# A change to a kernel

A Trainium2 kernel in Tile. Each change is traced through the code before it is run; then its result is given, and at the end why.

## The inputs

From the reference program:

~~~python
D_MODEL = 1024
BATCH = 1
SEQ = 1024
DEPTH = 1
MEM_LEN = 256
EPS = 1e-6
GM_WIDTH = D_MODEL
GM_CHUNK = 128
GM_GROUP_CH = 128
GM_GROUPS = GM_WIDTH // GM_GROUP_CH
S5_WIDTH = D_MODEL // 2
S5_GROUP_CH = 16
S5_GROUPS = S5_WIDTH // S5_GROUP_CH
S5_STATE = 64
CA_HEADS = 4
CA_HEAD_DIM = D_MODEL // CA_HEADS
FFN_HIDDEN = ((8 * D_MODEL + 3 * 256 - 1) // (3 * 256)) * 256
IN_COLS = 2 * GM_WIDTH + S5_WIDTH + 2 * D_MODEL
SPLIT_POINTS = (2 * GM_WIDTH, 2 * GM_WIDTH + S5_WIDTH, 2 * GM_WIDTH + S5_WIDTH + D_MODEL)
kernel_name = 'hybrid_gmlp_s5_memxattn_block'
~~~

The reference program's inputs, by name, type and shape:

~~~text
x: float32 [1, 1024, 1024]
mem: float32 [1, 256, 1024]
g_mix_pre: float32 [1, 1024]
w_in: float32 [1, 1024, 4608]
gm_ln_g: float32 [1, 1024]
gm_ln_b: float32 [1, 1024]
gm_w_s: float32 [1, 8, 128, 128]
gm_b_s: float32 [1, 8, 128]
s5_lam_re: float32 [1, 32, 64]
s5_lam_im: float32 [1, 32, 64]
s5_log_step: float32 [1, 32]
s5_b_re: float32 [1, 32, 64, 16]
s5_b_im: float32 [1, 32, 64, 16]
s5_c_re: float32 [1, 32, 16, 64]
s5_c_im: float32 [1, 32, 16, 64]
s5_d: float32 [1, 32, 16]
s5_w_glu: float32 [1, 512, 512]
w_br_gm: float32 [1, 1024, 1024]
w_br_s5: float32 [1, 512, 1024]
w_mix_out: float32 [1, 1024, 1024]
g_mix_post: float32 [1, 1024]
g_ca_pre: float32 [1, 1024]
g_mem: float32 [1, 1024]
ca_w_q: float32 [1, 1024, 1024]
ca_w_kv: float32 [1, 1024, 2048]
ca_w_o: float32 [1, 1024, 1024]
g_ca_post: float32 [1, 1024]
g_ffn_pre: float32 [1, 1024]
ffn_w_gu: float32 [1, 1024, 5632]
ffn_w_down: float32 [1, 2816, 1024]
g_ffn_post: float32 [1, 1024]
~~~

## The kernel

This version passes the check below. Parts that the changes do not touch are left out, as marked.

~~~python
import math
from contextlib import ExitStack
import concourse.bass as bass
import concourse.tile as tile
from concourse import mybir
from concourse._compat import with_exitstack
from concourse.masks import make_identity
F = mybir.dt.float32
R = mybir.dt.float32r
BF = mybir.dt.bfloat16
I32 = mybir.dt.int32
AF = mybir.ActivationFunctionType
ALU = mybir.AluOpType
AX = mybir.AxisListType
P = 128
D = 1024
SEQ = 1024
MEM = 256
EPS = 1e-6
NG = 32
NST = 64
CH = 16
HID = 2816
NACT = 38
NWS = 8
NRAW = 3
LOOK = 3
NCL = 4
NTAIL = 6
SIDES = ("A11", "S1", "S2", "S4", "A12", "S3", "A22")
MAGIC = 12582912.0
class Builder:
    def __init__(self, ctx, tc, ins):
        self.tc, self.nc, self.ins = tc, tc.nc, ins
        self.cp = ctx.enter_context(tc.tile_pool(name="cp", bufs=1))
        self.act = ctx.enter_context(tc.tile_pool(name="act", bufs=NACT))
        self.wr = ctx.enter_context(tc.tile_pool(name="wr", bufs=NRAW))
        self.ws = ctx.enter_context(tc.tile_pool(name="ws", bufs=NWS))
        self.pp = ctx.enter_context(tc.tile_pool(name="pp", bufs=8, space=bass.MemoryType.PSUM))
        self.dr = ctx.enter_context(tc.tile_pool(name="dr", bufs=1, space=bass.MemoryType.DRAM))
        self.jk = ctx.enter_context(tc.tile_pool(name="jk", bufs=2))
        self.stp = ctx.enter_context(tc.tile_pool(name="stp", bufs=8))
        self.now = 0
        self.queue = []
        self.plan = []
        self.nd = self.nsp = self.cur = 0
        self.live = 0
        self.raws, self.pairs = {}, {}
    def slot(self, dt=F):
        return self.act.tile([P, 1024], dt, name="act", tag="act")
    def bank(self):
        return self.pp.tile([P, 512], F, name="ps", tag="ps")
    def bg(self, gen, delay=1):
        self.queue.append([self.now + delay, gen])
    def sub(self):
        self.now += 1
        for q in list(self.queue):
            if q[0] <= self.now:
                n = next(q[1], None)
                if n is None:
                    self.queue.remove(q)
                else:
                    q[0] = self.now + n
        self.pump()
    def drain(self):
        while self.queue:
            self.sub()
    def pump(self, n=1):
        while n and self.nsp < len(self.plan) and self.live < NWS - 1 and self.nsp < self.cur + LOOK:
            self.split()
            n -= 1
    def load(self):
        while self.nd < len(self.plan) and self.nd < self.nsp + NRAW:
            src, shape = self.plan[self.nd][1:]
            t = self.wr.tile([P, 1024], F, name="wr", tag="wr")
            v = t if len(shape) == 1 else t.rearrange("p (k c) -> p k c", k=shape[0])
            self.nc.sync.dma_start(v, src)
            self.raws[self.nd] = t
            self.nd += 1
    def split(self):
        self.load()
        t = self.raws.pop(self.nsp)
        hi = self.ws.tile([P, 1024], R, name="ws", tag="ws")
        lo = self.ws.tile([P, 1024], R, name="ws", tag="ws")
        self.nc.scalar.copy(hi, t)
        self.nc.vector.tensor_tensor(out=lo, in0=t, in1=hi.bitcast(F), op=ALU.subtract)
        shape = self.plan[self.nsp][2]
# ... lines 88 to 92 left out
        self.load()
    def get(self, key):
        assert self.plan[self.cur][0] == key, (self.plan[self.cur][0], key)
        while self.nsp <= self.cur:
            assert self.live < NWS - 1
            self.split()
        self.cur += 1
        return self.pairs.pop(self.cur - 1)
    def rel(self):
        self.live -= 2
    def rsqrt_ops(self, y, v, t):
        yield lambda: self.ts(y.bitcast(I32), v.bitcast(I32), -0.5, ALU.mult, 1597463007.0, ALU.add)
        for _ in range(3):
            yield lambda: self.stt(t, y, -0.5, y, ALU.mult, ALU.mult)
            yield lambda: self.tt(t, t, v, ALU.mult)
            yield lambda: self.stt(y, t, 1.5, y, ALU.add, ALU.mult)
    def tt(self, out, a, b, op):
        self.nc.vector.tensor_tensor(out=out, in0=a, in1=b, op=op)
    def stt(self, out, a, s, b, op0, op1):
        self.nc.vector.scalar_tensor_tensor(out=out, in0=a, scalar=s, in1=b, op0=op0, op1=op1)
    def ts(self, out, a, s1, op0, s2=None, op1=None):
        if s2 is None:
            self.nc.vector.tensor_scalar(out=out, in0=a, scalar1=s1, scalar2=None, op0=op0)
        else:
            self.nc.vector.tensor_scalar(out=out, in0=a, scalar1=s1, scalar2=s2, op0=op0, op1=op1)
    def round(self, out, x, f):
        self.ts(out, x, f, ALU.mult, MAGIC, ALU.add)
        self.ts(out, out, -MAGIC, ALU.add)
# ... lines 121 to 175 left out
    def s5_params_a(self):
# ... lines 177 to 187 left out
        self.dT = self.cp.tile([CH, NG], F, name="dT", tag="dT")
# ... lines 189 to 208 left out
        tmp = self.pq[:, 576:704].rearrange("p (d g) -> p d g", d=4)
# ... lines 210 to 235 left out
        self.al, self.be = c(17), c(18)
# ... lines 237 to 245 left out
    def norm1(self, cs, sn, a, b):
        self.tt(a, cs, cs, ALU.mult)
        self.tt(b, sn, sn, ALU.mult)
        self.tt(a, a, b, ALU.add)
        self.ts(a, a, -0.5, ALU.mult, 1.5, ALU.add)
        self.tt(cs, cs, a, ALU.mult)
        self.tt(sn, sn, a, ALU.mult)
# ... lines 253 to 264 left out
        tmp = self.pq[:, 576:832].rearrange("p (i g) -> p i g", i=8)
# ... lines 266 to 330 left out
        al, be = (e.unsqueeze(2).to_broadcast([P, NG, CH]) for e in (self.al, self.be))
# ... lines 332 to 344 left out
    def s5_a(self, b):
        g = slice(4 * b, 4 * b + 4)
        S = self.s5s[b] = {}
# ... lines 348 to 377 left out
        uu = S["u"] = self.slot()
# ... lines 379 to 409 left out
        uu, bs = S["u"], S["bs"]
# ... lines 411 to 424 left out
        p1, p2 = self.bank(), self.bank()
# ... lines 426 to 444 left out
    def s5_d(self, b):
        nc, S = self.nc, self.s5s.pop(b)
        uu, cc = S["u"], S["cc"]
        py = self.bank()
# ... lines 449 to 460 left out
        yield 1
    def mm(self, ps, a, b, start, stop, more=False):
        self.nc.tensor.matmul(ps, a, b, start=start, stop=stop, skip_group_check=more)
    def mm3(self, ps, a, b, first, last, more=False):
        self.mm(ps, a[0], b[0], first, False, more)
        self.mm(ps, a[0], b[1], False, False, more)
        self.mm(ps, a[1], b[0], False, last, more)
    def put(self, dst, src):
        self.nc.scalar.copy(dst[0], src)
        self.nc.vector.tensor_tensor(out=dst[1], in0=src, in1=dst[0].bitcast(F), op=ALU.subtract)
    def put_scaled(self, dst, src, col):
        self.nc.scalar.mul(dst[0], src, col)
        self.stt(dst[1], src, col, dst[0].bitcast(F), ALU.mult, ALU.subtract)
    def pair(self):
        return self.slot(R), self.slot(R)
    def tblock(self, ps, w, c, xs, n=8, every=2):
        for k in range(n):
            self.mm3(ps, (w[0][:, k, c:c + 128], w[1][:, k, c:c + 128]), xs(k), k == 0, k == n - 1)
            if k % every == every - 1:
                self.sub()
    def nblock(self, pss, w, k0, xs, last):
        for t, ps in enumerate(pss):
            for kk in range(2):
                self.mm3(ps, xs(k0 + kk, t), (w[0][:, kk], w[1][:, kk]), k0 + kk == 0, last and kk == 1)
            self.sub()
    def rms_ops(self, st, n):
        v, y, t = st[:, 8:8 + n], st[:, 16:16 + n], st[:, 24:24 + n]
        yield lambda: self.ts(v, st[:, 0:n], 1.0 / D, ALU.mult, EPS, ALU.add)
        yield from self.rsqrt_ops(y, v, t)
    def rms(self, st, n):
        for f in self.rms_ops(st, n):
            f()
        return st[:, 16:16 + n]
    def rms_slow(self, st, n, k=4):
        for j, f in enumerate(self.rms_ops(st, n)):
            f()
            if j % k == k - 1:
                yield 1
    def newst(self):
        return self.stp.tile([P, 64], F, name="st", tag="st")
    def square(self, src, col, n=1024):
        j = self.jk.tile([P, 1024], BF, name="jk", tag="jk", bufs=1)
        self.nc.scalar.activation(out=j[:, 0:n], in_=src, func=AF.Square, accum_out=col)
    def bcast(self, src):
        t = self.slot()
        self.nc.sync.dma_start(t, src.partition_broadcast(P))
        return t
    def turn(self, xs, gi, dst, ks=range(8)):
        for k in ks:
            ps = self.bank()
            for t, x in enumerate(xs):
                self.nc.tensor.transpose(ps[:, t * 128:t * 128 + 128], x[:, k * 128:k * 128 + 128], self.ident)
            self.put_scaled(dst(k), ps[:, 0:128 * len(xs)], self.gc[:, gi * 8 + k:gi * 8 + k + 1])
            yield 1
    def halves(self):
        return [[None] * 4, [None] * 4]
    def hv(self, tt, half, k, new=False):
        if tt[half][k // 2] is None:
            assert new
            tt[half][k // 2] = self.pair()
        o = (k % 2) * 512
        return tuple(x[:, o:o + 512] for x in tt[half][k // 2])
    def consts(self):
        nc, i = self.nc, self.ins
        self.ident = self.cp.tile([P, P], F, name="ident", tag="ident")
        make_identity(nc, self.ident)
        g = self.cp.tile([32, P], F, name="grow", tag="grow")
        for j, n in enumerate(("g_mix_pre", "g_ca_pre", "g_ffn_pre", "g_mem")):
            nc.sync.dma_start(g[8 * j:8 * j + 8], i[n][0].rearrange("(k p) -> k p", p=P))
        self.gc = self.cp.tile([P, 32], F, name="gc", tag="gc")
        ps = self.bank()
        nc.tensor.transpose(ps[:, 0:32], g, self.ident[0:32, 0:32])
        nc.vector.tensor_copy(self.gc, ps[:, 0:32])
    def make_plan(self):
        i, pl = self.ins, self.plan
        T = lambda key, w, c, n=128: pl.append((key, w[:, c:c + n].rearrange("(k p) c -> p k c", p=P), (w.shape[0] // P, n)))
        N = lambda key, w, c, kp: pl.append((key, w[256 * kp:256 * kp + 256, c:c + 512].rearrange("(k p) c -> p k c", p=P), (2, 512)))
        kv, wi = i["ca_w_kv"][0], i["w_in"][0]
        for m in range(8):
            T(("k", m), kv, m * 128)
        for cb in range(2):
            for kp in range(4):
                N(("kv", cb, kp), kv, 1024 + cb * 512, kp)
        for kp in range(4):
            N(("s5", kp), wi, 2048, kp)
# ... lines 546 to 552 left out
        for m in range(4):
            T(("bs", m), i["w_br_s5"][0], m * 256, 256)
        for cb in range(2):
            for kp in range(4):
                N(("v", cb, kp), wi, 1024 + cb * 512, kp)
        for m in range(2, 8):
            T(("u", m), wi, m * 128)
        for m in range(8):
            T(("a", m), i["w_br_gm"][0], m * 128)
        for n in ("w_mix_out", "q", "ca_w_o"):
            for half in range(2):
                if n == "q":
                    for m in range(8):
                        T((n, half, m), i["ca_w_q"][0], m * 128)
                    continue
                for cb in range(2):
                    for kp in range(4):
                        N((n, half, cb, kp), i[n][0], cb * 512, kp)
        gu = i["ffn_w_gu"][0]
        for m in tuple(range(NCL)) * 2:
            T(("g", m), gu, m * 128)
            T(("uu", m), gu, HID + m * 128)
    def start(self):
        nc, i = self.nc, self.ins
        mem, x = i["mem"][0], i["x"][0]
        self.kvd = self.dr.tile([4, P, 1024], F, name="kvd", tag="kvd")
        ms = [self.slot() for _ in range(2)]
        for t, m in enumerate(ms):
            nc.sync.dma_start(m, mem[t * 128:t * 128 + 128])
        self.consts()
        self.load()
        xs = [self.slot() for _ in range(8)]
        lx = lambda half: [nc.sync.dma_start(xs[t], x[t * 128:t * 128 + 128]) for t in range(4 * half, 4 * half + 4)]
        lx(0)
        st = self.newst()
        for t, m in enumerate(ms):
            self.square(m, st[:, t:t + 1])
        self.pump()
        r = self.rms(st, 2)
        nc.scalar.mul(ms[0], ms[0], r[:, 0:1])
        self.ts(ms[1], ms[1], r[:, 1:2], ALU.mult)
        self.pump()
        mt = [self.pair(), self.pair()]
        mv = lambda k: tuple(s[:, (k % 4) * 256:(k % 4) * 256 + 256] for s in mt[k // 4])
        for _ in self.turn(ms, 3, mv):
            pass
        ms = None
        self.hT = [self.pair() for _ in range(8)]
        hs = self.hs = lambda half: lambda k: tuple(s[:, half * 512:half * 512 + 512] for s in self.hT[k])
        def xgen():
            for half in range(2):
                st = self.newst()
                for t in range(4):
                    self.square(xs[4 * half + t], st[:, t:t + 1])
                    yield 1
                if not half:
                    lx(1)
                r = self.rms(st, 4)
                for t in range(4):
                    self.ts(xs[4 * half + t], xs[4 * half + t], r[:, t:t + 1], ALU.mult)
                yield 4
                yield from self.turn(xs[4 * half:4 * half + 4], 0, hs(half))
                for t in range(4):
                    xs[4 * half + t] = None
            self.xok = True
            self.s5_load()
            self.bg(self.s5_gen(), 5)
        self.bg(xgen())
        for c in range(2):
            ks = self.slot()
            for m in range(4 * c, 4 * c + 4):
                if m % 2 == 0:
                    ps = self.bank()
                w = self.get(("k", m))
                self.tblock(ps[:, (m % 2) * 256:(m % 2) * 256 + 256], w, 0, mv, every=4)
                self.rel()
                if m % 2:
                    nc.scalar.copy(ks[:, (m % 4 - 1) * 256:(m % 4 + 1) * 256], ps)
            nc.scalar.dma_start(self.kvd[c], ks)
        vs = [self.slot(), self.slot()]
        for cb in range(2):
# ... lines 634 to 685 left out
        for half in range(2):
# ... lines 687 to 699 left out
    def gates(self):
        nc = self.nc
        self.gd = {n: self.dr.tile([8, P, 1024], F, name=n + "d", tag=n + "d") for n in ("ga", "gb", "mb")}
# ... lines 703 to 714 left out
    def u_block(self, m):
        w = self.get(("u", m))
        u = self.us[m] = self.slot()
        for half in range(2):
            ps = self.bank()
            self.tblock(ps, w, 0, self.hs(half))
            self.nc.scalar.activation(out=u[:, half * 512:half * 512 + 512], in_=ps, func=AF.Gelu_apprx_tanh)
            if half:
                self.rel()
# ... lines 724 to 750 left out
        def lg(m):
            gb[m] = self.slot()
            nc.sync.dma_start(gb[m], self.gd["gb"][m])
# ... lines 754 to 772 left out
    def tmp(self):
        return self.jk.tile([P, 512], F, name="tm", tag="tm")
    def v_phase(self):
# ... lines 776 to 780 left out
        def ln(half):
# ... lines 782 to 785 left out
            for t in range(4):
                j = self.jk.tile([P, 1024], BF, name="jk", tag="jk", bufs=1)
# ... lines 788 to 801 left out
        for cb in range(2):
# ... lines 803 to 822 left out
        def wturn():
            for h in range(2):
                ps = self.bank()
                for g in range(4):
                    o = (4 * h + g) * 128
                    nc.tensor.transpose(ps[:, g * 128:g * 128 + 128], w[:, o:o + 128], self.ident)
                nc.scalar.copy(self.wt[:, h * 512:h * 512 + 512], ps)
                yield 1
# ... lines 831 to 835 left out
        def gates(gs):
            for g in gs:
                yield from gate(g)
# ... lines 839 to 862 left out
        for _ in gate(7):
            pass
    def merge(self):
        nc = self.nc
        ld = {}
        def lg(m):
            ld[m] = (self.slot(), self.slot())
            nc.sync.dma_start(ld[m][0], self.gd["ga"][m])
            nc.sync.dma_start(ld[m][1], self.gd["mb"][m])
        lg(0)
        self.mg = self.halves()
        for m in range(8):
            if m < 7:
                lg(m + 1)
            w = self.get(("a", m))
            g, b = ld.pop(m)
            for half in range(2):
                o = slice(half * 512, half * 512 + 512)
                ps = self.bank()
                self.tblock(ps, w, 0, lambda k: tuple(s[:, o] for s in self.ygm[k]))
                self.tt(g[:, o], ps, g[:, o], ALU.mult)
                self.tt(g[:, o], g[:, o], b[:, o], ALU.add)
                self.put(self.hv(self.mg, half, m, True), g[:, o])
                if half:
                    self.rel()
        self.ygm = self.wt = self.vg = None
    def proj(self, key, src, resid, gpost, spill, gi, sink=None):
        nc = self.nc
        gB = self.bcast(gpost)
        dst = self.halves()
        def chain(half, st, os_, xr):
            self.tt(st[:, 0:4], st[:, 40:44], st[:, 44:48], ALU.add)
            yield from self.rms_slow(st, 4)
            nst = self.newst()
            for t in range(5):
                if t < 4:
                    self.stt(os_[t], os_[t], st[:, 16 + t:17 + t], gB, ALU.mult, ALU.mult)
                    self.tt(xr[t], xr[t], os_[t], ALU.add)
                if t:
                    self.square(xr[t - 1], nst[:, t - 1:t])
                    nc.scalar.dma_start(spill[4 * half + t - 1], xr[t - 1])
                yield 2
            yield from self.rms_slow(nst, 4)
            yield 1
            r = nst[:, 16:20]
            for t in range(4):
                if t % 2:
                    self.ts(os_[t], xr[t], r[:, t:t + 1], ALU.mult)
                else:
                    nc.scalar.mul(os_[t], xr[t], r[:, t:t + 1])
                yield 1
            yield 1
            if sink:
                yield from sink(half, os_)
            else:
                yield from self.turn(os_, gi, lambda k: self.hv(dst, half, k, True))
        for half in range(2):
            st = self.newst()
            if None in src[half]:
                self.drain()
            os_ = [self.slot() for _ in range(4)]
            xr = [self.slot() for _ in range(4)]
            for t in range(4):
                nc.sync.dma_start(xr[t], resid[4 * half + t])
            for cb in range(2):
                pss = [self.bank() for _ in range(4)]
                for kp in range(4):
                    w = self.get((key, half, cb, kp))
                    self.nblock(pss, w, 2 * kp, lambda k, t: tuple(s[:, t * 128:t * 128 + 128] for s in self.hv(src, half, k)), kp == 3)
                    self.rel()
                for t, ps in enumerate(pss):
                    self.square(ps, st[:, 40 + 4 * cb + t:41 + 4 * cb + t], 512)
                    nc.vector.tensor_copy(os_[t][:, cb * 512:cb * 512 + 512], ps)
            src[half] = None
            self.bg(chain(half, st, os_, xr))
        return dst
    def attention(self, hc):
        nc = self.nc
        kvs = [self.pair() for _ in range(4)]
        def lkv():
            for n in range(4):
                t = self.slot()
                nc.sync.dma_start(t, self.kvd[n])
                yield 6
                self.put(kvs[n], t)
        self.bg(lkv(), 12)
        kT = lambda h, dc: tuple(s[:, ((2 * h + dc) % 4) * 256:((2 * h + dc) % 4) * 256 + 256] for s in kvs[h // 2])
        vv = lambda mc, c: tuple(s[:, c * 128:c * 128 + 128] for s in kvs[2 + mc])
        q, o = self.halves(), self.halves()
        def qblock(half, m):
            w = self.get(("q", half, m))
            ps = self.bank()
            self.tblock(ps, w, 0, lambda k: self.hv(hc, half, k))
            self.put(self.hv(q, half, m, True), ps)
            self.rel()
        def head(half, h):
            e = self.slot()
            st = self.newst()
            ev = e.rearrange("p (t m) -> p t m", t=4)
            for b in range(2):
                ps = self.bank()
                for t in range(2):
                    for dc in range(2):
                        qq = self.hv(q, half, 2 * h + dc)
                        c = (2 * b + t) * 128
                        self.mm3(ps[:, t * 256:t * 256 + 256], tuple(s[:, c:c + 128] for s in qq), kT(h, dc), dc == 0, dc == 1)
                mx = st[:, 2 * b:2 * b + 2]
                nc.vector.tensor_reduce(out=mx, in_=ps.rearrange("p (t m) -> p t m", t=2), axis=AX.X, op=ALU.max)
                self.ts(mx, mx, -1.0 / 16, ALU.mult)
                for t in range(2):
                    k = 2 * b + t
                    nc.scalar.activation(out=ev[:, k], in_=ps[:, t * 256:t * 256 + 256], func=AF.Exp, scale=1.0 / 16,
                                         bias=st[:, k:k + 1], accum_out=st[:, 8 + k:9 + k])
                yield 1
# ... lines 977 to 981 left out
            for mc in range(2):
                ps = self.bank()
                for t in range(4):
                    c = t * 256 + mc * 128
                    nc.tensor.transpose(ps[:, t * 128:t * 128 + 128], e[:, c:c + 128], self.ident)
                self.put(tuple(s[:, mc * 512:mc * 512 + 512] for s in p), ps)
                yield 1
            yield 1
            for db in range(2):
                ps = self.bank()
                for mc in range(2):
                    self.mm3(ps, vv(mc, 2 * h + db), tuple(s[:, mc * 512:mc * 512 + 512] for s in p), mc == 0, mc == 1)
                self.put(self.hv(o, half, 2 * h + db, True), ps)
                yield 1
        def heads(half):
            def two(h):
                yield from head(half, h)
                yield from head(half, h + 2)
            self.bg(two(0))
            self.bg(two(1), 6)
        for m in range(8):
            qblock(0, m)
# ... lines 1004 to 1008 left out
        heads(1)
        return o
    def fx(self, name, k, new=False):
        tt = self.fxs.setdefault(name, [None, None])
        if tt[k // 2] is None:
            assert new
            tt[k // 2] = self.pair()
        o = (k % 2) * 512
        return tuple(x[:, o:o + 512] for x in tt[k // 2])
    def f_sink(self, half, os_):
        nc = self.nc
        f = self.ff
        f[half] = [self.slot() for _ in range(4)]
        v = lambda h, k: f[h][k // 2][:, (k % 2) * 512:(k % 2) * 512 + 512]
        names = (("11", "21"), ("12", "22"))[half]
        for k in range(8):
            ps = self.bank()
            for t, x in enumerate(os_):
                nc.tensor.transpose(ps[:, t * 128:t * 128 + 128], x[:, k * 128:k * 128 + 128], self.ident)
            nc.scalar.mul(v(half, k), ps, self.gc[:, 16 + k:17 + k])
            self.put(self.fx(names[k // 4], k % 4, True), v(half, k))
            yield 1
        os_.clear()
        if half == 0:
            return
        yield 2
        for k in range(4):
            b11, b21, b12, b22 = v(0, k), v(0, k + 4), v(1, k), v(1, k + 4)
            self.tt(b11, b12, b11, ALU.subtract)
            self.tt(b12, b22, b12, ALU.subtract)
            self.tt(b22, b22, b11, ALU.subtract)
            self.tt(b21, b21, b22, ALU.subtract)
            yield 2
            for n, b in (("T1", b11), ("T3", b12), ("T2", b22), ("T4", b21)):
                self.put(self.fx(n, k, True), b)
                yield 1
            if k % 2:
                for h in range(2):
                    f[h][k // 2] = f[h][k // 2 + 2] = None
    def f_prep(self, m, raw):
        nc = self.nc
        g, u = raw
        g0, g1, u0, u1 = g[:, 0:512], g[:, 512:1024], u[:, 0:512], u[:, 512:1024]
        def op(src):
            t = self.ws.tile([P, 1024], R, name="ws", tag="ws")
            self.live += 1
            self.put((t[:, 0:512], t[:, 512:1024]), src)
            self.ops.append(t)
        def room(n=2):
            while self.live >= NWS:
                yield 1
        s, d = self.tmp(), self.tmp()
        for n in range(7):
            if n == 1:
                self.tt(s, u0, u1, ALU.add)
            elif n == 2:
                self.tt(d, g0, u0, ALU.subtract)
            elif n == 3:
                self.tt(s, s, g0, ALU.subtract)
            elif n == 5:
                self.tt(s, g1, s, ALU.subtract)
            yield from room()
            op((g0, s, d, s, g1, s, u1)[n])
            yield 1
    def f_raw(self, m):
        gu = self.ins["ffn_w_gu"][0]
        raw = self.wr.tile([P, 1024], F, name="wr", tag="wr"), self.slot()
        for t, c in zip(raw, (m * 128, HID + m * 128)):
            self.nc.sync.dma_start(t.rearrange("p (k c) -> p k c", k=8), gu[:, c:c + 128].rearrange("(k p) c -> p k c", p=P))
        return raw
    def f_preps(self, ms):
        raw = self.f_raw(ms[0])
        for m in ms:
            nxt = self.f_raw(m + 1) if m + 1 in ms else None
            yield 1
            yield from self.f_prep(m, raw)
            raw = nxt
    def ffn(self, out):
        nc = self.nc
        nm = HID // P
        np_ = nm // 2
        actd = self.dr.tile([7 * np_ + NCL // 2, P, 512], F, name="actd", tag="actd")
        at = lambda side, j: actd[SIDES.index(side) * np_ + j]
        late = []
        def store(*new):
            while late:
                nc.scalar.dma_start(*late.pop(0))
            late.extend(new)
        def plain(m, half):
            xs = lambda k: self.fx(("11", "21", "12", "22")[2 * half + k // 4], k % 4)
            p1, p2 = self.bank(), self.bank()
            self.tblock(p1, self.get(("g", m)), 0, xs)
            t = self.slot()[:, 0:512]
            nc.scalar.activation(out=t, in_=p1, func=AF.Silu)
            self.rel()
            self.tblock(p2, self.get(("uu", m)), 0, xs)
            self.tt(t, t, p2, ALU.mult)
            self.rel()
            j = m // 2
            store((actd[7 * np_ + j] if half and m % 2 == 0 else at(("A22" if half else "A12") if m % 2 else "A11", j), t))
        def sides(e, o, z, j):
            h0, h1 = slice(0, 512), slice(512, 1024)
            self.tt(z[:, h0], e[:, h1], o[:, h1], ALU.add)
            self.tt(z[:, h1], z[:, h0], e[:, h0], ALU.subtract)
            self.tt(e[:, h1], e[:, h0], e[:, h1], ALU.subtract)
            self.tt(e[:, h0], o[:, h0], z[:, h1], ALU.subtract)
            return (at("S1", j), z[:, h0]), (at("S2", j), z[:, h1]), (at("S3", j), e[:, h1]), (at("S4", j), e[:, h0])
        def back():
            for j in range(NCL // 2):
                e, o, z = (self.slot() for _ in range(3))
                for t, l in ((e, (at("A11", j), actd[7 * np_ + j])), (o, (at("A12", j), at("A22", j)))):
                    for c in range(2):
                        nc.sync.dma_start(t[:, c * 512:c * 512 + 512], l[c])
                yield 8
                st = sides(e, o, z, j)
                yield 4
                for d in st:
                    nc.scalar.dma_start(*d)
                e = o = z = st = None
                yield 1
        def prod(ps, name, first, drop):
            while not self.ops:
                self.sub()
            w = self.ops.pop(0)
            for k in range(4):
                self.mm3(ps, (w[:, k * 128:k * 128 + 128], w[:, 512 + k * 128:640 + k * 128]), self.fx(name, k),
                         first and k == 0, k == 3, not first)
                if k == 2:
                    self.sub()
            self.live -= 1
            if drop:
                del self.fxs[name]
            self.sub()
        even = []
        def strassen(m):
            end = m == nm - 1
            b, d, e, c = (self.bank() for _ in range(4))
            o, z = self.slot(), self.slot()
            p1, p5, p7, sa = o[:, 0:512], o[:, 512:1024], z[:, 0:512], z[:, 512:1024]
            prod(b, "11", True, end)
            nc.scalar.copy(p1, b)
            prod(d, "T1", True, end)
            nc.scalar.copy(p5, d)
            prod(e, "T3", True, end)
            nc.scalar.copy(p7, e)
            prod(c, "T2", True, end)
            self.tt(p1, c, p1, ALU.add)
            self.tt(p7, p7, p5, ALU.add)
            self.tt(p7, p7, p1, ALU.add)
            prod(b, "21", False, end)
            nc.scalar.activation(out=sa, in_=b, func=AF.Silu)
            prod(d, "22", False, end)
            self.tt(p5, d, p1, ALU.add)
            nc.scalar.activation(out=p5, in_=p5, func=AF.Silu)
            prod(e, "T4", False, end)
            self.tt(p1, e, p1, ALU.add)
            self.tt(p1, p1, sa, ALU.mult)
            self.tt(p5, p5, p7, ALU.mult)
            j = m // 2
            if m % 2 == 0:
                even.append(o)
                store((at("A11", j), p1))
            else:
                store()
                store((at("A12", j), p1), (at("A22", j), p5), *sides(even.pop(), o, z, j))
        self.ops = []
        for half in range(2):
            for m in range(NCL):
                plain(m, half)
                if half and m == NCL - 2:
                    self.bg(self.f_preps(range(NCL, nm)))
        while self.ff[1][3] is not None:
            self.sub()
        del self.fxs["12"]
        ops = []
        for m in range(NCL, nm):
            if m == NCL + 1:
                self.bg(back())
            if m == nm - 1:
                self.bg(self.d_prep(actd, ops), 8)
            strassen(m)
        self.fxs = None
        store()
        self.down(ops, out)
    def d_prep(self, actd, ops):
        nc = self.nc
        np_ = HID // P // 2
        dn = self.ins["ffn_w_down"][0]
        wd, al = {}, []
        n = len(SIDES) * np_
        h = slice(0, 512), slice(512, 1024)
        A, S = ALU.add, ALU.subtract
        def lw(s):
            p, k = divmod(s, np_)
            q = {0: (0, 0), 1: (0, 1), 2: (1, 1), 4: (1, 0)}.get(p)
            if q is None:
                return
            m = 2 * k + q[0]
            if m not in wd:
                wd[m] = self.slot()
            nc.sync.dma_start(wd[m][:, h[q[1]]], dn[m * P:m * P + P, h[q[1]]])
        def la(s):
            t = self.wr.tile([P, 1024], F, name="wr", tag="wr")
            al.append(t)
            c = min(2, n - s)
            nc.sync.dma_start(t[:, 0:c * 512].rearrange("p (m c) -> p m c", m=c), actd[s:s + c].rearrange("m p c -> p m c"))
        ahead = 6
        def sums():
            for first, f in ((np_ - 2, lambda: self.tt(a[:, h[0]], a[:, h[1]], a[:, h[0]], S)),
                             (2 * np_ - 2, lambda: self.tt(a[:, h[0]], b[:, h[1]], a[:, h[0]], S)),
                             (3 * np_, lambda: self.tt(a[:, h[1]], b[:, h[1]], a[:, h[1]], S)),
                             (4 * np_ + 1, lambda: self.tt(b[:, h[0]], b[:, h[0]], a[:, h[0]], S))):
                for k in range(np_):
                    a, b = wd[2 * k], wd.get(2 * k + 1)
                    yield first + k, f
            a = b = None
            yield n, None
        todo = sums()
        nxt = None
        for s in range(ahead):
            if s < 4 and s % 2 == 0:
                la(s)
            lw(s)
        for s in range(n):
            p, k = divmod(s, np_)
            end = s >= n - NTAIL
            while (len(ops) >= NTAIL) if end else (self.live > NWS - 2 or len(ops) >= 3):
                yield 1
            m, o = ((0, 0), (0, 0), (0, 0), (1, 1), (1, 0), (0, 1), (1, 0))[p]
            src = wd[2 * k + m][:, h[o]]
            if end:
                t, w = self.slot(R), self.slot(R)
            else:
                t, w = (self.ws.tile([P, 1024], R, name="ws", tag="ws") for _ in range(2))
                self.live += 2
            x = al[0][:, h[s % 2]]
            nc.scalar.copy(w[:, h[0]], src)
            nc.scalar.copy(t[:, h[0]], x)
            if s >= np_ - 2:
# ... lines 1248 to 1264 left out
    def down(self, ops, out):
        nc = self.nc
        np_ = HID // P // 2
        h = slice(0, 512), slice(512, 1024)
        A = ALU.add
        X, Y = ([self.bank() for _ in range(4)] for _ in range(2))
        xr = [None] * 8
        def take():
            while not ops:
                self.sub()
            return ops.pop(0)
        def mm(ps, op, t, first, last, more):
            a, w = op
            self.mm3(ps, (a[:, t * 128:t * 128 + 128], a[:, 512 + t * 128:640 + t * 128]), (w[:, h[0]], w[:, h[1]]), first, last, more)
        def run(ps, first, n=np_, then=None):
            for k in range(n):
                op = take()
                for t in range(4):
                    mm(ps[t], op, t, first and k == 0, k == np_ - 1, not first)
                    if then and k == np_ - 1:
                        then(t)
                    if t % 2:
                        self.sub()
                self.live -= 2
                op = None
        def quarters():
            s = self.slot(), self.slot()
            return [s[t // 2][:, h[t % 2]] for t in range(4)]
        def each(*fs, wait=1):
            for t in range(4):
                for f in fs:
                    f(t)
                    yield wait
        def lx(ts_):
            for t in ts_:
                xr[t] = self.slot()
                nc.sync.dma_start(xr[t], self.x2d[t])
# ... lines 1302 to 1317 left out
        p1 = quarters()
        self.bg(each(lambda t: nc.scalar.copy(p1[t], X[t])))
        run(Y, True)
        p5 = quarters()
# ... lines 1322 to 1334 left out
        u3 = quarters()
        run(X, False, then=lambda t: nc.scalar.copy(u3[t], X[t]))
        st = self.newst()
        def mid():
            yield from each(lambda t: self.tt(p5[t], u3[t], p5[t], A),
                            lambda t: self.square(p5[t], st[:, 40 + t:41 + t], 512))
            self.ts(st[:, 40:44], st[:, 40:44], EPS * D, A)
            yield from each(lambda t: self.tt(p5[t], p5[t], gB[:, h[1]], ALU.mult))
        self.bg(mid())
        p1 = None
        run(X, False, np_ - NTAIL)
        o = quarters()
        tail = [take() for _ in range(NTAIL)]
        pend = None
        for t in range(4):
            for j, op in enumerate(tail):
                mm(X[t], op, t, False, j == NTAIL - 1, True)
                if j % 2:
                    self.sub()
                if j == 1 and pend:
                    pend()
            q, b = st[:, 44 + t:45 + t], st[:, 40 + t:41 + t]
# ... lines 1357 to 1365 left out
            def pend(t=t, r=r):
                x = xr[4 + t]
                y = out[(4 + t) * P:(4 + t) * P + P]
                for q, c in ((o[t], h[0]), (p5[t], h[1])):
                    self.stt(q, q, r, x[:, c], ALU.mult, A)
                    nc.sync.dma_start(y[:, c], q)
        self.drain()
        pend()
    def go(self, out):
        i = self.ins
        self.make_plan()
        self.s5s, self.yq, self.us, self.zok, self.xok = {}, {}, {}, False, False
        self.x1d = self.dr.tile([8, P, 1024], F, name="x1d", tag="x1d")
        self.x2d = self.dr.tile([8, P, 1024], F, name="x2d", tag="x2d")
        self.start()
        self.s5_in()
        self.gates()
        self.s5_out()
        self.v_phase()
        self.gm_phase()
        self.merge()
        xr = i["x"][0].rearrange("(t p) c -> t p c", p=P)
        hc = self.proj("w_mix_out", self.mg, xr, i["g_mix_post"][0], self.x1d, 1)
        self.mg = None
        o = self.attention(hc)
        self.fxs, self.ff = {}, [None, None]
        self.proj("ca_w_o", o, self.x1d, i["g_ca_post"][0], self.x2d, 2, self.f_sink)
        self.ffn(out)
@with_exitstack
def block_kernel(ctx, tc, *aps):
    ins = dict(zip(_INS, aps))
    with tc.manual_schedule():
        Builder(ctx, tc, ins).go(aps[len(_INS)][0])
_INS = ['x', 'mem', 'g_mix_pre', 'w_in', 'gm_ln_g', 'gm_ln_b', 'gm_w_s', 'gm_b_s',
        's5_lam_re', 's5_lam_im', 's5_log_step', 's5_b_re', 's5_b_im', 's5_c_re', 's5_c_im',
        's5_d', 's5_w_glu', 'w_br_gm', 'w_br_s5', 'w_mix_out', 'g_mix_post',
        'g_ca_pre', 'g_mem', 'ca_w_q', 'ca_w_kv', 'ca_w_o', 'g_ca_post',
        'g_ffn_pre', 'ffn_w_gu', 'ffn_w_down', 'g_ffn_post']
_OUTS = [((1, 1024, 1024), 'float32')]
def kernel(**inputs):
    import numpy as _np
    import concourse.bacc as _bacc
    import concourse.tile as _tile
    from concourse import mybir as _mybir
    from concourse.bass_utils import run_bass_kernel_spmd as _run
    nc = _bacc.Bacc("TRN2", target_bir_lowering=False, num_devices=1)
    arrays, args = {}, []
    for name in _INS:
        a = _np.ascontiguousarray(inputs[name])
        arrays[f"in_{name}_dram"] = a
        args.append(nc.dram_tensor(f"in_{name}_dram", a.shape, _mybir.dt.from_np(a.dtype), kind="ExternalInput").ap())
    for i, (shape, dtype) in enumerate(_OUTS):
        dt = _mybir.dt.from_np(_np.dtype(dtype))
        args.append(nc.dram_tensor(f"out_{i}_dram", shape, dt, kind="ExternalOutput").ap())
    with _tile.TileContext(nc) as tc:
        block_kernel(tc, *args)
    r = _run(nc, [arrays], core_ids=[0])
    got = tuple(r.results[0][f"out_{i}_dram"] for i in range(len(_OUTS)))
    return got[0]
~~~

## The check

Each version is built for the chip and then run in the instruction-level simulator with its race detector on. The run must end, and the outputs must be finite and agree with the reference within bounds. A version can fail by a data race, a semaphore race, a deadlock, NaN or inf, wrong values, a read of memory that it has not written, or a refusal by the build. The simulator fills memory that was never written with NaN and refuses most reads of bytes that still belong to an earlier tile. Tile gives a tile its slot at its first write; tiles of one tag take their slots in the order in which the code first writes them, while other ready work may be reordered; a deadlock over slots is found when the kernel is built.

## Change 1, to the kernel above

~~~diff
--- before.py
+++ after.py
@@ -25,7 +25,6 @@
 NWS = 8
 NRAW = 3
 LOOK = 3
-NCL = 4
 NTAIL = 6
 SIDES = ("A11", "S1", "S2", "S4", "A12", "S3", "A22")
 MAGIC = 12582912.0
@@ -568,10 +567,6 @@
                 for cb in range(2):
                     for kp in range(4):
                         N((n, half, cb, kp), i[n][0], cb * 512, kp)
-        gu = i["ffn_w_gu"][0]
-        for m in tuple(range(NCL)) * 2:
-            T(("g", m), gu, m * 128)
-            T(("uu", m), gu, HID + m * 128)
     def start(self):
         nc, i = self.nc, self.ins
         mem, x = i["mem"][0], i["x"][0]
@@ -925,6 +920,8 @@
             for t in range(4):
                 nc.sync.dma_start(xr[t], resid[4 * half + t])
             for cb in range(2):
+                if sink and half and cb:
+                    self.bg(self.f_preps())
                 pss = [self.bank() for _ in range(4)]
                 for kp in range(4):
                     w = self.get((key, half, cb, kp))
@@ -1026,7 +1023,8 @@
             for t, x in enumerate(os_):
                 nc.tensor.transpose(ps[:, t * 128:t * 128 + 128], x[:, k * 128:k * 128 + 128], self.ident)
             nc.scalar.mul(v(half, k), ps, self.gc[:, 16 + k:17 + k])
-            self.put(self.fx(names[k // 4], k % 4, True), v(half, k))
+            if names[k // 4] != "12":
+                self.put(self.fx(names[k // 4], k % 4, True), v(half, k))
             yield 1
         os_.clear()
         if half == 0:
@@ -1045,67 +1043,73 @@
             if k % 2:
                 for h in range(2):
                     f[h][k // 2] = f[h][k // 2 + 2] = None
-    def f_prep(self, m, raw):
-        nc = self.nc
+    def f_raw(self, kind, m):
+        gu = self.ins["ffn_w_gu"][0]
+        ld = lambda t, c: self.nc.sync.dma_start(t.rearrange("p (k c) -> p k c", k=8),
+                                                 gu[:, c:c + 128].rearrange("(k p) c -> p k c", p=P))
+        g, u = self.wr.tile([P, 1024], F, name="wr", tag="wr"), None
+        ld(g, m * 128)
+        if kind != "first":
+            u = self.slot()
+            ld(u, HID + m * 128)
+        return g, u
+    def f_prep(self, kind, raw):
         g, u = raw
-        g0, g1, u0, u1 = g[:, 0:512], g[:, 512:1024], u[:, 0:512], u[:, 512:1024]
+        g0, g1 = g[:, 0:512], g[:, 512:1024]
         def op(src):
+            while self.live >= NWS:
+                yield 1
             t = self.ws.tile([P, 1024], R, name="ws", tag="ws")
             self.live += 1
             self.put((t[:, 0:512], t[:, 512:1024]), src)
             self.ops.append(t)
-        def room(n=2):
-            while self.live >= NWS:
+            yield 1
+        if kind == "first":
+            yield from op(g0)
+            yield from op(g1)
+            return
+        u0, u1 = u[:, 0:512], u[:, 512:1024]
+        s, d = self.tmp(), self.tmp()
+        self.tt(d, u0, u1, ALU.add)
+        if kind == "all":
+            yield from op(g0)
+            yield from op(d)
+            self.tt(s, d, g0, ALU.subtract)
+            yield from op(s)
+            yield from op(g1)
+        else:
+            self.tt(s, d, g0, ALU.subtract)
+            yield from op(s)
+            yield from op(d)
+        self.tt(d, g0, u0, ALU.subtract)
+        yield from op(d)
+        self.tt(s, g1, s, ALU.subtract)
+        yield from op(s)
+        yield from op(u1)
+    def f_preps(self):
+        while self.nd < len(self.plan):
+            yield 1
+        raw = self.f_raw(*self.todo[0])
+        while self.nsp < len(self.plan):
+            yield 1
+        for j, (kind, m) in enumerate(self.todo):
+            while kind != "first" and self.ff[1][3] is not None:
                 yield 1
-        s, d = self.tmp(), self.tmp()
-        for n in range(7):
-            if n == 1:
-                self.tt(s, u0, u1, ALU.add)
-            elif n == 2:
-                self.tt(d, g0, u0, ALU.subtract)
-            elif n == 3:
-                self.tt(s, s, g0, ALU.subtract)
-            elif n == 5:
-                self.tt(s, g1, s, ALU.subtract)
-            yield from room()
-            op((g0, s, d, s, g1, s, u1)[n])
+            nxt = self.f_raw(*self.todo[j + 1]) if j + 1 < len(self.todo) else None
             yield 1
-    def f_raw(self, m):
-        gu = self.ins["ffn_w_gu"][0]
-        raw = self.wr.tile([P, 1024], F, name="wr", tag="wr"), self.slot()
-        for t, c in zip(raw, (m * 128, HID + m * 128)):
-            self.nc.sync.dma_start(t.rearrange("p (k c) -> p k c", k=8), gu[:, c:c + 128].rearrange("(k p) c -> p k c", p=P))
-        return raw
-    def f_preps(self, ms):
-        raw = self.f_raw(ms[0])
-        for m in ms:
-            nxt = self.f_raw(m + 1) if m + 1 in ms else None
-            yield 1
-            yield from self.f_prep(m, raw)
+            yield from self.f_prep(kind, raw)
             raw = nxt
     def ffn(self, out):
         nc = self.nc
         nm = HID // P
         np_ = nm // 2
-        actd = self.dr.tile([7 * np_ + NCL // 2, P, 512], F, name="actd", tag="actd")
+        actd = self.dr.tile([7 * np_, P, 512], F, name="actd", tag="actd")
         at = lambda side, j: actd[SIDES.index(side) * np_ + j]
         late = []
         def store(*new):
             while late:
                 nc.scalar.dma_start(*late.pop(0))
             late.extend(new)
-        def plain(m, half):
-            xs = lambda k: self.fx(("11", "21", "12", "22")[2 * half + k // 4], k % 4)
-            p1, p2 = self.bank(), self.bank()
-            self.tblock(p1, self.get(("g", m)), 0, xs)
-            t = self.slot()[:, 0:512]
-            nc.scalar.activation(out=t, in_=p1, func=AF.Silu)
-            self.rel()
-            self.tblock(p2, self.get(("uu", m)), 0, xs)
-            self.tt(t, t, p2, ALU.mult)
-            self.rel()
-            j = m // 2
-            store((actd[7 * np_ + j] if half and m % 2 == 0 else at(("A22" if half else "A12") if m % 2 else "A11", j), t))
         def sides(e, o, z, j):
             h0, h1 = slice(0, 512), slice(512, 1024)
             self.tt(z[:, h0], e[:, h1], o[:, h1], ALU.add)
@@ -1113,19 +1117,6 @@
             self.tt(e[:, h1], e[:, h0], e[:, h1], ALU.subtract)
             self.tt(e[:, h0], o[:, h0], z[:, h1], ALU.subtract)
             return (at("S1", j), z[:, h0]), (at("S2", j), z[:, h1]), (at("S3", j), e[:, h1]), (at("S4", j), e[:, h0])
-        def back():
-            for j in range(NCL // 2):
-                e, o, z = (self.slot() for _ in range(3))
-                for t, l in ((e, (at("A11", j), actd[7 * np_ + j])), (o, (at("A12", j), at("A22", j)))):
-                    for c in range(2):
-                        nc.sync.dma_start(t[:, c * 512:c * 512 + 512], l[c])
-                yield 8
-                st = sides(e, o, z, j)
-                yield 4
-                for d in st:
-                    nc.scalar.dma_start(*d)
-                e = o = z = st = None
-                yield 1
         def prod(ps, name, first, drop):
             while not self.ops:
                 self.sub()
@@ -1140,53 +1131,74 @@
                 del self.fxs[name]
             self.sub()
         even = []
-        def strassen(m):
+        def first(m):
+            b, c = self.bank(), self.bank()
+            t = self.slot()
+            prod(b, "11", True, False)
+            nc.scalar.copy(t[:, 0:512], b)
+            prod(c, "21", True, False)
+            self.tt(t[:, 512:1024], c, t[:, 0:512], ALU.add)
+            nc.scalar.activation(out=t[:, 512:1024], in_=t[:, 512:1024], func=AF.Silu)
+            store((self.pd[m], t))
+        def block(kind, m):
             end = m == nm - 1
-            b, d, e, c = (self.bank() for _ in range(4))
-            o, z = self.slot(), self.slot()
-            p1, p5, p7, sa = o[:, 0:512], o[:, 512:1024], z[:, 0:512], z[:, 512:1024]
-            prod(b, "11", True, end)
-            nc.scalar.copy(p1, b)
-            prod(d, "T1", True, end)
-            nc.scalar.copy(p5, d)
-            prod(e, "T3", True, end)
-            nc.scalar.copy(p7, e)
-            prod(c, "T2", True, end)
-            self.tt(p1, c, p1, ALU.add)
-            self.tt(p7, p7, p5, ALU.add)
-            self.tt(p7, p7, p1, ALU.add)
-            prod(b, "21", False, end)
-            nc.scalar.activation(out=sa, in_=b, func=AF.Silu)
+            b, d = self.bank(), self.bank()
+            if kind == "all":
+                e = self.bank()
+                o, z = self.slot(), self.slot()
+                o0, o1, z0, sa = o[:, 0:512], o[:, 512:1024], z[:, 0:512], o[:, 0:512]
+                prod(b, "11", True, end)
+                nc.scalar.copy(o0, b)
+                prod(d, "T1", True, end)
+                nc.scalar.copy(o1, d)
+                prod(b, "T2", False, end)
+                nc.scalar.copy(z0, b)
+                prod(e, "21", True, end)
+                self.tt(o0, e, o0, ALU.add)
+                nc.scalar.activation(out=o0, in_=o0, func=AF.Silu)
+            else:
+                if end:
+                    del self.fxs["11"], self.fxs["21"]
+                o, z = self.oz[m]
+                o0, o1, z0, sa = o[:, 0:512], o[:, 512:1024], z[:, 0:512], z[:, 512:1024]
+                prod(b, "T2", True, end)
+                self.tt(z0, b, o0, ALU.add)
+                prod(d, "T1", True, end)
+                self.tt(o1, d, o0, ALU.add)
+            prod(b, "T3", False, end)
+            self.tt(o1, b, o1, ALU.add)
             prod(d, "22", False, end)
-            self.tt(p5, d, p1, ALU.add)
-            nc.scalar.activation(out=p5, in_=p5, func=AF.Silu)
-            prod(e, "T4", False, end)
-            self.tt(p1, e, p1, ALU.add)
-            self.tt(p1, p1, sa, ALU.mult)
-            self.tt(p5, p5, p7, ALU.mult)
+            self.tt(z0, d, z0, ALU.add)
+            nc.scalar.activation(out=z0, in_=z0, func=AF.Silu)
+            prod(b, "T4", False, end)
+            if kind != "all":
+                self.tt(o0, b, o0, ALU.add)
+                self.tt(o0, o0, sa, ALU.mult)
+            else:
+                self.tt(o0, b, sa, ALU.mult)
+            self.tt(o1, o1, z0, ALU.mult)
             j = m // 2
             if m % 2 == 0:
                 even.append(o)
-                store((at("A11", j), p1))
+                store((at("A11", j), o0))
             else:
                 store()
-                store((at("A12", j), p1), (at("A22", j), p5), *sides(even.pop(), o, z, j))
-        self.ops = []
-        for half in range(2):
-            for m in range(NCL):
-                plain(m, half)
-                if half and m == NCL - 2:
-                    self.bg(self.f_preps(range(NCL, nm)))
-        while self.ff[1][3] is not None:
-            self.sub()
-        del self.fxs["12"]
+                store((at("A12", j), o0), (at("A22", j), o1), *sides(even.pop(), o, z, j))
         ops = []
-        for m in range(NCL, nm):
-            if m == NCL + 1:
-                self.bg(back())
+        for j, (kind, m) in enumerate(self.todo):
+            if kind == "first":
+                first(m)
+                continue
+            while self.ff[1][3] is not None:
+                self.sub()
             if m == nm - 1:
                 self.bg(self.d_prep(actd, ops), 8)
-            strassen(m)
+            for k, n in self.todo[j:j + 2]:
+                if k == "rest" and n not in self.oz:
+                    o, z = self.oz[n] = self.slot(), self.slot()
+                    nc.sync.dma_start(o[:, 0:512], self.pd[n][:, 0:512])
+                    nc.sync.dma_start(z[:, 512:1024], self.pd[n][:, 512:1024])
+            block(kind, m)
         self.fxs = None
         store()
         self.down(ops, out)
@@ -1389,6 +1401,11 @@
         self.mg = None
         o = self.attention(hc)
         self.fxs, self.ff = {}, [None, None]
+        self.ops, self.oz = [], {}
+        nm = HID // P
+        ms = [m for m in range(nm) if m % 3 != 2]
+        self.todo = [("first", m) for m in ms] + [("rest" if m in ms else "all", m) for m in range(nm)]
+        self.pd = self.dr.tile([nm, P, 1024], F, name="pd", tag="pd")
         self.proj("ca_w_o", o, self.x1d, i["g_ca_post"][0], self.x2d, 2, self.f_sink)
         self.ffn(out)
 @with_exitstack
~~~

### Trace

1. Hunks in order.
- `NCL` removed; plan loses the `("g", m)`/`("uu", m)` entries.
- `proj`: starts `f_preps()` at half 1, cb 1 when `sink` is set.
- `f_sink`: no `put` for "12".
- `f_raw`/`f_prep`/`f_preps`: kinds "first", "rest", "all"; tags wr, act, ws, tm.
- `ffn`: `actd` has 77 rows; `plain`, `back` removed; `first`, `block` added; PSUM tag ps; reloads from `pd`.
- `go`: `self.todo`, `self.oz`, DRAM tile `pd` [22,128,1024].

2. Notation. nm=22. `ms` = 0,1,3,4,...,18,19,21 (15 blocks); m=21 is "rest". F11, F21 are the lower and upper k halves of token half 0; F12, F22 the same for half 1. From `f_sink`: T1=F12−F11, T3=F22−F12, T2=F22−F12+F11, T4=F21−T2. Required: G0=g0F11+g1F21, G1=g0F12+g1F22, U0=u0F11+u1F21, U1=u0F12+u1F22. With S1=u0+u1, S2=S1−g0, S3=g0−u0, S4=g1−S2.

3. What are the intended identities? P1=g0F11. The operand orders are, for "all": g0, S1, S2, g1, S3, S4, u1; for "rest": S2, S1, S3, S4, u1. The products:
- "all": b=P1, o0=P1; d=S1·T1, o1=S1T1; b+=S2·T2, z0=P1+S2T2; e=g1F21, o0=silu(G0).
- b+=S3·T3, so b=P1+S2T2+S3T3; o1=b+S1T1.
- d+=S4·F22; z0=S1T1+S4F22+P1+S2T2.
- b+=u1·T4; o0=b·sa.

4. Test with scalars g0=1, g1=2, u0=3, u1=5, F11=7, F21=11, F12=13, F22=19. S1=8, S2=7, S3=−2, S4=−5. T1=6, T3=6, T2=13, T4=−2. Required G0=29, G1=51, U0=76, U1=134.
- P1=7, S1T1=48, S2T2=91, S3T3=−12, S4F22=−95, u1T4=−10.
- z0=48−95+7+91=51=G1.
- o1=7+91−12+48=134=U1.
- b final=7+91−12−10=76=U0. "all" agrees.

5. "rest": `first` stores `pd[m]` = [P1 | silu(P1+g1F21)]. o0=P1, sa=silu(G0). b=91; z0=98; d=48; o1=55; b=79; o1=134; d=−47; z0=51; b=69; o0=69+7=76, times sa. It agrees. `d` is overwritten by `g0−u0` only after `op(d)` issued its `put`, and Tile tracks that WAR on the tm tile. `s` holds S2 until `g1−s`.

6. Accumulation flags. Each bank tile is [128,512] fp32, a whole bank. The Trainium skill, "PSUM — Partial Sum Buffer", states that the written-bits stay set until the next first matmul on that bank and that ScalarE/VectorE do not alter them. `b` and `d` each get one `first=True` product, later ones `first=False` with `more`, so they add. `e` and `c` are other banks. At most 3 banks per block, out of 8. Intermediate reads of `b` come before the next `prod` in program order on the same tile, and Tile orders them.

7. Does `f_preps` disturb the weight plan? It waits for `self.nd == len(self.plan)` before its first wr tile, so that tile is first written after the plan's last wr tile. With NRAW=3: `nd` reaches the end when nsp=len−3, at which point three plan raws are loaded and unsplit. The fourth wr tile's DMA on the sync queue must wait for the split of raw len−3. That split is on ScalarE/VectorE and needs only its own DMA, earlier on sync, and ws slots freed by matmuls. The part of `split` that increments `nsp` is left out (lines 88 to 92); if the increment precedes its closing `self.load()`, `nd` reaches len right after split len−4, which is the case above. Does that split wait on a later sync DMA? At half 1, cb 1 the `xr` loads are already issued, and no plan load remains. The chain of half 0 uses scalar DMAs. No cycle forms. The next wr tile comes only after `nsp == len`, when all three plan raws have their readers issued.

8. wr in the steady state: `raw` plus `nxt`, two live of three. `la` in `d_prep` takes wr tiles 8 subs into block 21. `prod` calls `sub` twice, so 8 subs is four products in; the last ops (S4, u1) run ahead up to `live` 8, so raw 21's readers are issued by then. Two `la` tiles plus raw 21 make three.

9. Are "first" operands ready? `f_preps` ops begin during the last weights of `proj`, bounded by `self.live >= NWS`. `get` asserts `live < NWS − 1` only while `nsp <= cur`, and the ops start after all splits. `first` calls `self.fx("11", k)` without `new`, which asserts the pair exists. Chain half 0 started at the end of half 0; half 1 runs 2·4·4=32 subs. The chain needs: `rms_slow` with 11 ops gives 2 yields, then 10, 2, 1, 4, 1: about 21 subs with the start delay, then 8 sink steps, ending near sub 29 of 32. "11" and "21" are fully written before `ffn` starts.

10. The wait `self.ff[1][3] is not None`. If `ff[1]` were still `None` this would raise. `ffn` tests it after 15 `first` blocks, 60 subs or more; sink half 1 starts about 21 subs in, runs 8+2+4·6=34 more and ends near 55. In `f_preps` it is tested for j=15, at most 8 ops (4 blocks) ahead, near sub 44, when `ff[1]` is a list; it yields until the T pairs exist. `f[1][3]` is cleared at k=3, after the last `put`.

11. `pd` write before read. `store` delays each DMA by one call. `pd[21]` is left in `late` after the last `first` and is flushed by block 0's `store`. Reloads at j=15 read `pd[0]`, `pd[1]`, long issued; `pd[21]` is read at the block for m=20. All reads follow the writes on a Tile DRAM tile. `z0` and `o1` are written before read; `sides` writes both halves of `z` after `sa`, `z0` are consumed. For "all" with even m, `z[:,512:]` is never read.

12. act slots (38). Pairs 11, 21, 22, T1–T4: 7·4=28, dropping "12" saves 4. During sink 1: `ff` 8, shrinking; 11, 21, 22 hold 12; `os_`, `xr` 8, `gB` 1, `first` tiles 2. At k=0: 8+12+8(T, first pairs)+2+1 u=31; k=2: 4+12+16+3=35. In blocks: 28, `u` raw and next 2, current o,z 2, next o,z 2, `even` 1, late `z` and `o`, `e` up to 3: for m=1→2, late holds o1, z1, e0 while block 2 takes 2 and `oz[3]` 2, u 2: 28+3+4+2=37. It fits by one, with late tiles flushed only at the end of block 2. At m=20→21, `del` of 11 and 21 releases 8 before `d_prep` takes its `wd` slots; the rest of `d_prep` is left out.

13. `actd`: for j=0..10 all seven sides are stored by the even/odd pair, 77 rows; `d_prep` reads rows 0,1 and 2,3 (A11), written long before. Rows for j=10: A11 is flushed at block 21's `store()`, the rest by the final `store()`.

14. Weighing. The algebra checks for both kinds, flags and DRAM order close, and no certain fault appears. The riskiest place is the act count of 37 of 38 with the `oz` prefetch on the sync queue, closed by `store` releasing the late tiles; a slot deadlock at build would be the likeliest failure. The forecast is a pass.

Verdict before the run: it passes the check (chance of passing: 66 in 100).

### Result

The version passed the check.

## Why change 1 passed

A near version deadlocked:

~~~text
DeadlockException: Deadlock detected!
Tile act_9126 (needed by I-9176, InstTensorCopy from kernel.py::1159) is waiting for a slot of tag 'act' (without tag= or offset=, a tile's tag is its name) of pool 'act' (bufs=38); all of that tag's slots are held by act_7963, act_7964, act_7999, act_8000, act_8031, act_8032, act_8067, act_8068, act_8467, act_8468, act_8501, act_8502, act_8579, act_8580, act_8589, act_8590, act_8603, act_8604, act_8613, act_8614, act_8683, act_8732, act_8733, act_8739, act_8740, act_8753, act_8754, act_8760, act_8761, act_8842, act_8843, act_8981, act_8983, act_8984, act_9098, act_9100, act_9101, act_9125.
[cut]
~~~

From that version to this one:

~~~diff
--- before.py
+++ after.py
@@ -1053,8 +1053,4 @@
             u = self.slot()
             ld(u, HID + m * 128)
-        if kind == "rest":
-            o, z = self.oz[m] = self.slot(), self.slot()
-            self.nc.sync.dma_start(o[:, 0:512], self.pd[m][:, 0:512])
-            self.nc.sync.dma_start(z[:, 512:1024], self.pd[m][:, 512:1024])
         return g, u
     def f_prep(self, kind, raw):
@@ -1164,5 +1160,5 @@
                 if end:
                     del self.fxs["11"], self.fxs["21"]
-                o, z = self.oz.pop(m)
+                o, z = self.oz[m]
                 o0, o1, z0, sa = o[:, 0:512], o[:, 512:1024], z[:, 0:512], z[:, 512:1024]
                 prod(b, "T2", True, end)
@@ -1190,5 +1186,5 @@
                 store((at("A12", j), o0), (at("A22", j), o1), *sides(even.pop(), o, z, j))
         ops = []
-        for kind, m in self.todo:
+        for j, (kind, m) in enumerate(self.todo):
             if kind == "first":
                 first(m)
@@ -1198,4 +1194,9 @@
             if m == nm - 1:
                 self.bg(self.d_prep(actd, ops), 8)
+            for k, n in self.todo[j:j + 2]:
+                if k == "rest" and n not in self.oz:
+                    o, z = self.oz[n] = self.slot(), self.slot()
+                    nc.sync.dma_start(o[:, 0:512], self.pd[n][:, 0:512])
+                    nc.sync.dma_start(z[:, 512:1024], self.pd[n][:, 512:1024])
             block(kind, m)
         self.fxs = None
~~~

The tightest resource is the act tag (`NACT = 38`). By the check's rule, a tile takes its slot at its first write, in code order, and a slot deadlock is found at build. The message names that pool and lists 38 holders.

The peak comes at the first "all" block, m=2. The seven `fx` pair sets hold 28 slots. `late` holds three more (`o`, `z` of block 1, the `even` tile of block 0), whose DMAs go out only at block 2's closing `store`.

In the near version `f_raw` loaded the `oz` pair along with `u`. `f_preps` runs ahead with `raw` and `nxt`, so two pairs were resident. The message names tiles by id only; the ids likely read: act_8683, act_8842 and act_8843 the late three, act_8981 and act_9098 the `u` tiles, act_8983, act_8984, act_9100 and act_9101 two `oz` pairs, act_9125 `o`. That is 28+3+2+4+1=38. act_9126 is needed at line 1159, five lines above `if end:` (line 1164 in the diff), which is `nc.scalar.copy(z0, b)`; this `z` is the 39th, and the `store` that frees slots lies behind it. No program was built.

Here the loads sit in `ffn` under `for k, n in self.todo[j:j + 2]:`, one block ahead only. At m=2 only `oz[3]` is loaded: 28+3+2+2+2=37. At m=6 it is also 37: late 3, `oz[6]` and `oz[7]` 4, `u` 2.

On a chip. No chip run of this version is shown, and a pass in the simulator leaves that open.

The trace in hindsight. Step 12 decided it: 28+3+4+2=37 of 38 recounts, and the near run confirms that two more slots deadlock. One claim there is false: "`del` of 11 and 21 releases 8". The 8 is right, but the slots go after their last readers, block 20's `prod` calls; `self.oz` keeps 30 tiles named and the build passes. Step 14 credited `store`; the margin comes from the window `self.todo[j:j + 2]`. Step 7 rested on left-out lines of `split`, steps 8, 12 and 13 on left-out lines of `d_prep`. The pass settles those orderings and the act doubt for the build and the simulator.

To carry over. When a change adds a prefetch into a Tile tag that is nearly full, count its slots at the worst block boundary. Include tiles whose store is deferred, and check how far ahead the code that issues the first write runs.
